# A change to a kernel

A Trainium2 kernel in Tile. Each change is traced through the code before it is run; then its result is given, and at the end why.

## The inputs

From the reference program:

~~~python
D_MODEL = 1024
BATCH = 1
SEQ = 512
DEPTH = 2
HEAD_DIM = 64
N_HEADS_TOTAL = D_MODEL // HEAD_DIM
A_Q_HEADS = N_HEADS_TOTAL // 4
A_KV_HEADS = max(1, A_Q_HEADS // 2)
B_HEADS = (N_HEADS_TOTAL - A_Q_HEADS) // 2
C_HEADS = N_HEADS_TOTAL - A_Q_HEADS - B_HEADS
A_Q_W = A_Q_HEADS * HEAD_DIM
A_KV_W = A_KV_HEADS * HEAD_DIM
B_W = B_HEADS * HEAD_DIM
C_W = C_HEADS * HEAD_DIM
MIX_W = A_Q_W + B_W + C_W
IN_COLS = A_Q_W + 2 * A_KV_W + 3 * B_W + 3 * C_W
GRID_W = 64
AXIAL_THETA = 10000.0
NA_ROWS_MAX = 8
NA_COLS = 16
C_BRANCHES = ((128, 1), (512, 4), (2048, 16))
ROPE_THETA = 500000.0
ROPE_DIMS = HEAD_DIM // 4
Q_BLOCK = 128
N_EXPERTS = 16
EC_CAPACITY = 2
D_FF_EXPERT = 1024
D_PLE = 256
EPS = 1e-6
NEG_INF = -1e30
kernel_name = "hybrid_parallel_heads_ec_moe_encoder"
_drawn_inputs = setup_inputs
def setup_inputs(seed: int = 0) -> dict:
    key = jax.random.key(seed)
    ks = jax.random.split(key, 20)
    f32 = jnp.float32
    nrm = lambda k, shape, sc: jax.random.normal(k, shape, f32) * sc
    gain = lambda k, shape: 1.0 + 0.05 * jax.random.normal(k, shape, f32)
    return {
        "x": nrm(ks[0], (BATCH, SEQ, D_MODEL), 1.0),
        "p": nrm(ks[1], (DEPTH, BATCH, SEQ, D_PLE), 1.0),
        "g_mix": gain(ks[2], (DEPTH, D_MODEL)),
        "w_in": nrm(ks[3], (DEPTH, D_MODEL, IN_COLS), D_MODEL ** -0.5),
        "qk_gain": gain(ks[4], (DEPTH, 3, 2, HEAD_DIM)),
        "na_bias": nrm(ks[5], (DEPTH, B_HEADS, 2 * NA_ROWS_MAX - 1, 2 * NA_COLS - 1), 0.1),
        "g_out": gain(ks[6], (DEPTH, MIX_W)),
        "w_out": nrm(ks[7], (DEPTH, MIX_W, D_MODEL), MIX_W ** -0.5),
        "g_ffn": gain(ks[8], (DEPTH, D_MODEL)),
        "w_router": nrm(ks[9], (DEPTH, D_MODEL, N_EXPERTS), D_MODEL ** -0.5),
        "w_gate": nrm(ks[10], (DEPTH, N_EXPERTS, D_MODEL, D_FF_EXPERT), D_MODEL ** -0.5),
        "w_up": nrm(ks[11], (DEPTH, N_EXPERTS, D_MODEL, D_FF_EXPERT), D_MODEL ** -0.5),
        "w_down": nrm(ks[12], (DEPTH, N_EXPERTS, D_FF_EXPERT, D_MODEL), D_FF_EXPERT ** -0.5),
        "g_ple": gain(ks[13], (DEPTH, D_MODEL)),
        "w_ple_gate": nrm(ks[14], (DEPTH, D_MODEL, D_MODEL), D_MODEL ** -0.5),
        "w_ple_proj": nrm(ks[15], (DEPTH, D_PLE, D_MODEL), D_PLE ** -0.5),
    }
def setup_inputs(seed=0):
    import zlib
    import numpy as np
    out = dict(_drawn_inputs(seed))
    spreads = {}
    factors = {'g_ple': 6.114}
    for name, (base, spread) in spreads.items():
        noise = np.random.default_rng([zlib.crc32(name.encode()), seed]).standard_normal(out[name].shape)
        drawn = base * np.exp(spread * noise) if base else spread * noise
        out[name] = __import__('jax').numpy.asarray(drawn.astype(out[name].dtype))
    for name, factor in factors.items():
        out[name] = (out[name] * factor).astype(out[name].dtype)
    return out
~~~

## The kernel

This version passes the check below. Parts that the changes do not touch are left out, as marked.

~~~python
from contextlib import ExitStack
import ml_dtypes
import numpy as np
import concourse.bass as bass
import concourse.tile as tile
from concourse import mybir
from concourse._compat import with_exitstack
from concourse.masks import make_identity
BF16 = mybir.dt.bfloat16
F32 = mybir.dt.float32
F32R = mybir.dt.float32r
U32 = mybir.dt.uint32
AF = mybir.ActivationFunctionType
ALU = mybir.AluOpType
AX = mybir.AxisListType
PSUM = bass.MemoryType.PSUM
DRAM = bass.MemoryType.DRAM
D = 1024
SEQ = 512
DEPTH = 2
IN_COLS = 2816
NE = 16
FF = 1024
DP = 256
EPS = 1e-6
BPAD = 16
NABIAS = 6 * 15 * 31
NEG = -1e30
SLOT = 2048
NSLOT = 18
IN_BLOCKS = (("cq", 1664, 384), ("ck", 2048, 384), ("cv", 2432, 384), ("a", 0, 512), ("bq", 512, 384),
             ("bk", 896, 384), ("bv", 1280, 384))
SET_EXP, SET_SILU, SET_SIG = "natural_log_exp_and_others", "silu_and_others", "sigmoid_and_others"
PACE = (1.0, 0.75, 0.8)
# ... lines 35 to 41 stand in the diff
    rows, cols = orig // 64, orig % 64
    def ang(pos, n, theta):
        inv = np.float32(theta) ** (-np.arange(0, n, 2, dtype=np.float32) / np.float32(n))
        return pos.astype(np.float32)[:, None] * inv[None, :].astype(np.float32)
    ar, ac, a1 = ang(rows, 32, 10000.0), ang(cols, 32, 10000.0), ang(orig, 16, 500000.0)
    cosa = np.concatenate([np.cos(ar), np.cos(ar), np.cos(ac), np.cos(ac)], 1)
    sina = np.concatenate([-np.sin(ar), np.sin(ar), -np.sin(ac), np.sin(ac)], 1)
    cosc = np.concatenate([np.cos(a1), np.cos(a1)], 1)
    sinc = np.concatenate([-np.sin(a1), np.sin(a1)], 1)
    def tiles(a):
        return a.astype(np.float32).reshape(4, 128, -1).transpose(1, 0, 2).reshape(128, -1)
    rope = np.concatenate([tiles(cosa), tiles(sina), tiles(cosc), tiles(sinc)], 1)
    dd = np.abs(orig[:, None] - orig[None, :])
    n = ((dd <= 64).astype(int) + ((dd % 4 == 0) & (dd <= 256)) + (dd % 16 == 0))
    logn = np.where(n > 0, np.log(np.maximum(n, 1)), NEG)
    maskb = []
    for i, kc0 in ((0, 0), (1, 8), (3, 32)):
        c = 16 * i + np.arange(128) // 8
        kc = kc0 + np.arange(256) // 8
        cs = np.clip(c - 8, 0, 48)
        ok = (kc[None, :] >= cs[:, None]) & (kc[None, :] < cs[:, None] + 16)
        maskb.append(np.where(ok, 0.0, NEG))
    p, f, t = np.arange(128)[:, None], np.arange(128)[None, :], np.arange(7)[None, :, None] - 3
    before = (f % 8 < p % 8)[:, None, :] | ((f % 8 == p % 8)[:, None, :] & (16 * t + (f // 8 - p // 8)[:, None, :] < 0))
# ... lines 66 to 69 left out
class Slots:
# ... lines 71 to 80 left out
    def want(self, key, loads):
        self.queue.append((key, loads))
# ... lines 83 to 116 left out
    def tile(self, i):
        self.free.remove(i)
        t = self.lent.get(i, self.pool).tile([128, SLOT], F32, tag=f"slot{i}", name=f"slot{i}", bufs=1)
        self.where[id(t)] = (i, t)
        return t
# ... lines 122 to 125 left out
    def give(self, *tiles):
        for t in tiles:
            self.free.append(self.where.pop(id(t))[0])
        self.pump()
class Side:
    def __init__(self):
        self.queue = []
        self.credit = 0.0
        self.pace = 1.0
    def start(self, items, pace):
        self.queue.extend(items)
        self.pace = pace
        self.credit = 0.0
    def step(self, cost):
        if not self.queue:
            return
        self.credit += cost * self.pace
        while self.queue and self.credit > 0:
            c, f = self.queue.pop(0)
            f()
            self.credit -= c
    def drain(self):
        while self.queue:
            self.queue.pop(0)[1]()
@with_exitstack
def trunk(ctx: ExitStack, tc: tile.TileContext, x, p, w_in, qk_gain, na_bias, w_out,
# ... lines 152 to 158 stand in the diff
    h = pool.tile([128, 4, D], F32, name="h")
    slots = Slots(nc, pool)
    side = Side()
    class Phase:
        def __init__(self, name, side="left"):
            self.cm = tc.tile_pool(name=name, bufs=1, side=side, reuse_waits="tile")
            self.pool = self.cm.__enter__()
        def tile(self, n, tag, bufs=1, p=128):
            return self.pool.tile([p, n], F32, tag=tag, name=tag, bufs=bufs)
        def close(self):
            self.cm.__exit__(None, None, None)
    bk = [pps.tile([128, 512], F32, name=f"bank{i}") for i in range(8)]
    MAIN, FREE = (0, 1, 2, 3), (4, 5, 6, 7)
    PAIRS = ((0, 1), (2, 3), (4, 5), (6, 7))
    def rows_ap(ap, i, c0=0, n=D):
        return bass.AP(tensor=ap.tensor, offset=ap.offset + 16 * i * D + c0,
                       ap=[[D, 16], [64 * D, 8], [1, n]])
    def plan(l):
        for name, c0, w in IN_BLOCKS:
            for hf in range(2):
                slots.want((l, name, hf),
                           [(lambda t, w=w: t[:, 0:4 * w].rearrange("q (k c) -> q k c", k=4),
                             w_in[l, 512 * hf:512 * hf + 512, c0:c0 + w].rearrange("(k q) c -> q k c", q=128))])
# ... lines 182 to 189 left out
        mat(("out",), w_out[l], (2, 3))
        slots.want((l, "out", 0),
                   [(lambda t, s=s: t[64 * s:64 * s + 64, :].rearrange("q (k f) -> q k f", k=2),
                     w_out[l, 128 * s:128 * s + 128, :].rearrange("(k q) f -> q k f", q=64)) for s in range(2)])
        mat(("out",), w_out[l], (1,))
        for e in range(0, NE, 2):
            if e == 2 * EMBED:
                chunks(("pp",), w_ple_proj[l])
            for name, w in (("g", w_gate), ("u", w_up), ("d", w_down)):
                for i in range(4):
                    for j in range(2):
                        slots.want((l, name, e + j, i), [(lambda t: t, w[l, e + j, i])])
        chunks(("ple",), w_ple_gate[l])
    ph = Phase("init")
    vrow = ph.tile(128, "vrow", p=64)
    S.dma_start(out=vrow, in_=gains)
    for l in range(depth):
        plan(l)
    nc.sync.dma_start(out=h[:, 0, :], in_=rows_ap(x, 0))
    slots.keep(NSLOT - 1)
    for t in range(1, 4):
        nc.sync.dma_start(out=h[:, t, :], in_=rows_ap(x, t))
    ident = pool.tile([128, 128], F32, name="ident")
# ... lines 213 to 219 stand in the diff
    st = pool.tile([128, 60], F32, name="st")
    def rsqrt(dst, ms, a, b):
        S.activation(a, ms, AF.Ln)
        S.activation(a, a, AF.Exp, scale=-0.5)
        V.scalar_tensor_tensor(b, a, -0.5, a, ALU.mult, ALU.mult)
        V.tensor_mul(b, b, ms)
        V.scalar_tensor_tensor(dst, b, 1.5, a, ALU.add, ALU.mult)
    ss4, ms4, ta4, tb4 = (st[:, 4 * i:4 * i + 4] for i in range(4))
    rtok = st[:, 16:20]
    rtok2 = st[:, 20:24]
    lsm = [st[:, 24 + 4 * i:28 + 4 * i] for i in range(3)]
    tokf = st[:, 36:44]
    gatec = st[:, 44:52]
    rslot = st[:, 52:60]
    def unused(n):
        return ph.pool.tile([128, D], BF16, tag="unused", name="unused", bufs=1)[:, 0:n]
    def square_sum(t):
        S.activation(unused(D), h[:, t, :], AF.Square, accum_out=ss4[:, t:t + 1])
    def rstd_chain():
        V.tensor_scalar(ms4, ss4, 1.0 / D, EPS, ALU.mult, ALU.add)
        rsqrt(rtok, ms4, ta4, tb4)
    live = [0]
    def split(src, n, c=None):
        if c is None:
            live[0] += 1
            c = ph.tile(1024, "ch", 4)
        hi, lo = c[:, 0:n], c[:, 512:512 + n]
        S.copy(hi.bitcast(F32R), src)
        G.tensor_tensor(lo.bitcast(F32R), src, hi, ALU.subtract)
        return hi.bitcast(F32R), lo.bitcast(F32R)
    def evac_split(hi, lo, b, g):
        S.activation(hi.bitcast(F32R), b, AF.Copy, scale=g)
        V.scalar_tensor_tensor(lo.bitcast(F32R), b, g, hi, ALU.mult, ALU.subtract)
    def four(t):
        return t.rearrange("q (j s) -> q j s", j=4)
    def tile_T(t, banks, hi, lo=None, g=None):
        for f in range(2):
# ... lines 257 to 263 stand in the diff
            if lo is None:
                if f == 0:
                    S.copy(four(hi[f])[:, :, c], four(b))
                else:
                    V.tensor_copy(four(hi[f])[:, :, c], four(b))
            else:
                for j in range(4):
                    evac_split(four(hi[f])[:, j, c], four(lo[f])[:, j, c], b[:, 128 * j:128 * j + 128], g(4 * f + j))
    class Project:
        def __init__(self, banks, n, lhs, wsrc, ks=range(8), lead=0, tail=2, pre=None, fin=None, used=None):
            self.banks, self.n, self.lhs, self.wsrc = banks, n, lhs, wsrc
            self.pre, self.fin, self.used = pre, fin, used
            self.ks = list(ks)
            nk = len(self.ks)
            tail = min(tail, nk)
            self.lead = lead
            self.order = [(i, t) for t in range(4) for i in range(lead)]
            self.order += [(i, t) for i in range(lead, nk - tail) for t in range(4)]
            self.order += [(i, t) for t in range(4) for i in range(nk - tail, nk)]
            self.parts = []
            self.given = 0
            self.begun = 0
        def give(self, parts):
            self.parts.extend(parts)
            self.given = len(parts)
        def ensure(self, upto):
            while len(self.parts) <= min(upto, len(self.ks) - 1) and live[0] < 4:
# ... lines 291 to 294 left out
                self.parts.append(split(src, self.n))
# ... lines 296 to 301 left out
        def run(self, at=None, nxt=None):
            at = {i: list(v) for i, v in (at or {}).items()}
# ... lines 304 to 309 left out
            for i, t in self.order:
                if i > begun:
                    self.ensure(i + 2)
                    begun = i
                    for f in at.pop(i, []):
# ... lines 315 to 319 left out
                b = bk[self.banks[t]][:, 0:self.n]
                a = self.lhs(0, k)[:, 128 * t:128 * t + 128].bitcast(F32R)
                c = self.lhs(1, k)[:, 128 * t:128 * t + 128].bitcast(F32R)
                mm(b, a, wh, start=seen[t] == 0, stop=False)
                mm(b, a, wl, start=False, stop=False)
                mm(b, c, wh, start=False, stop=seen[t] == nk - 1)
# ... lines 326 to 334 left out
            for i in sorted(at):
                for f in at[i]:
# ... lines 337 to 374 left out
    ph, pa = Phase("mix"), Phase("attention", "right")
    slots.keep(NSLOT - 3)
    layer = Layer(0)
    for l in range(depth):
# ... lines 379 to 381 left out
        sa = ph.tile(368, "sa")
# ... lines 383 to 400 left out
        wr = ph.tile(256, "wr").rearrange("q (k e) -> q k e", k=8)
# ... lines 402 to 410 left out
        def fin_qk(t):
            raw[t] = pa.tile(384, "raw", 4)
            S.copy(raw[t], bk[MAIN[t]][:, 0:384])
        def post_qk(nq, nk, gq, mode, par, dst):
# ... lines 415 to 420 left out
            rows = dict(raw)
            def stat(t):
                sq = pa.tile(384, "w")
                S.activation(sq[:, 0:w], rows[t][:, 0:w], AF.Square)
                V.tensor_reduce(ss[:, t, :], heads(sq[:, 0:w]), axis=AX.X, op=ALU.add)
            def chain():
                V.tensor_tensor(msv, ss, rtok2[:, :, None].to_broadcast([128, 4, nh]), ALU.mult)
# ... lines 428 to 432 left out
                V.tensor_tensor(rq, tv, rtok[:, :, None].to_broadcast([128, 4, nh]), ALU.mult)
            def norm(t):
                y = heads(rows[t][:, 0:w])
                V.tensor_tensor(y, y, rq[:, t, :, None].to_broadcast([128, nh, 64]), ALU.mult)
                for a, b, g in ((0, nq, gq), (nq, nh, gq + 1)):
                    if b > a and not (mode == "b" and b == nq):
                        V.tensor_tensor(y[:, a:b], y[:, a:b], gain[:, g, None, :].to_broadcast([128, b - a, 64]),
                                        ALU.mult)
                if mode == "a":
                    z = heads(pa.tile(384, "w")[:, 0:w])
                    for hf in range(2):
                        zo = z.rearrange("q a (x f d) -> q a x f d", x=2, f=2)[:, :, :, hf, :]
                        yi = y.rearrange("q a (x f d) -> q a x f d", x=2, f=2)[:, :, :, 1 - hf, :]
                        sv = sina[:, t].rearrange("q (x f d) -> q x f d", x=2, f=2)[:, :, hf, :]
                        V.tensor_tensor(zo, yi, sv[:, None].to_broadcast([128, nh, 2, 16]), ALU.mult)
                    V.tensor_tensor(y, y, cosa[:, t, None, :].to_broadcast([128, nh, 64]), ALU.mult)
                    V.tensor_tensor(y, y, z, ALU.add)
                elif mode == "c":
                    z = pa.tile(384, "w")[:, 0:16 * nh].rearrange("q (a d) -> q a d", d=16)
                    for hf in range(2):
                        V.tensor_tensor(z[:, :, 8 * hf:8 * hf + 8], y[:, :, 8 - 8 * hf:16 - 8 * hf],
                                        sinc[:, t, None, 8 * hf:8 * hf + 8].to_broadcast([128, nh, 8]), ALU.mult)
                    V.tensor_tensor(y[:, :, 0:16], y[:, :, 0:16],
                                    cosc[:, t, None, :].to_broadcast([128, nh, 16]), ALU.mult)
                    V.tensor_tensor(y[:, :, 0:16], y[:, :, 0:16], z, ALU.add)
# ... lines 458 to 464 stand in the diff
                else:
                    V.tensor_copy(d, four(b)[:, 0:nh // 2, :])
            return {0: [lambda: stat(0), lambda: stat(1)], 1: [lambda: stat(2), lambda: stat(3), chain],
                    2: [lambda: norm(0)], 3: [lambda: norm(1)], 4: [lambda: tr(0), lambda: norm(2)],
                    5: [lambda: tr(1), lambda: norm(3)], 6: [lambda: tr(2)], 7: [lambda: tr(3)]}
        def fin_v(c0, dst):
            n = dst.shape[2]
            return lambda t: S.activation(dst[:, t, :], bk[MAIN[t]][:, c0:c0 + n], AF.Copy, scale=rtok[:, t:t + 1])
        def stats_h():
            stats()
            V.tensor_tensor(rtok2, rtok, rtok, ALU.mult)
        def gains_h():
            tc.keep_in_program_order(V.tensor_tensor(gain[:, 3], gain[:, 2], gain[:, 3], ALU.mult))
            tc.keep_in_program_order(G.tensor_tensor(wr[:, :, 0:16], wr[:, :, 0:16], gcols[:, 2, l, :, None].to_broadcast([128, 8, 16]), ALU.mult))
        groups = {"c": (640, 384, 0), "a": (0, 256, 1), "b": (256, 384, 2)}
        mt, mts, og = {}, [], {}
        class Attention:
            SB = (4, 5)
            def __init__(self, kind, pairs, ptb):
                self.kind, self.pairs, self.ptb = kind, pairs, ptb
                self.units = []
                for pi in range(len(pairs)):
                    for hf in range(2):
                        for q in ((0,) if kind == "b" else (0, 1)):
                            for s in range(2):
                                self.units.append((2 * pi + hf, s, q))
                self.pw, self.ow = {}, {}
            def qk(self, n):
                hp, _, q = self.units[n]
                pr = self.pairs[hp // 2]
# ... lines 495 to 498 left out
                for t, k0, o, w in spans:
                    for s in range(2):
                        r = slice(64 * s, 64 * s + 64)
                        mm(bk[self.SB[s]][:, o:o + w], pr["q"][r, 128 * t:128 * t + 128], pr["k"][r, k0:k0 + w],
                           start=True, stop=True)
            def soft(self, n):
                hp, s, q = self.units[n]
                b = bk[self.SB[n % 2]]
                pp = self.pw[n] = pa.tile(512, "p", 3)
                parts = 2 if self.kind == "b" else 1
                i0 = parts * n % 32
                for i in range(parts):
                    w = 512 // parts
                    nm, ls = negm[:, i0 + i:i0 + i + 1], lsum[:, i0 + i:i0 + i + 1]
                    pv, sv = pp[:, w * i:w * i + w], b[:, w * i:w * i + w]
                    if self.kind == "a":
                        V.tensor_reduce(nm, sv, axis=AX.X, op=ALU.max, negate=True)
                        S.activation(pv, sv, AF.Exp, bias=nm, accum_out=ls)
                        continue
                    if self.kind == "b":
                        t = 2 * (hp % 2) + i
                        bias = bmt[(2 * (hp // 2) + s) % 2][:, 256 * (0, 1, 1, 2)[t]:256 * (0, 1, 1, 2)[t] + 256]
                    else:
                        bias = four(logn)[:, 2 * (hp % 2) + q, :]
                    V.tensor_tensor_reduce(pv, in0=sv, in1=bias, scale=-1.0, scalar=3e38, op0=ALU.add, op1=ALU.min,
                                           accum_out=nm)
                    S.activation(pv, pv, AF.Exp, bias=nm, scale=-1.0, accum_out=ls)
                r = rl[:, i0:i0 + parts]
                V.reciprocal(r, lsum[:, i0:i0 + parts])
                for i in range(parts):
                    pv = pp[:, w * i:w * i + w]
                    V.tensor_scalar(pv, pv, r[:, i:i + 1], None, ALU.mult)
                hd = 2 * (hp // 2) + s
                if self.kind == "b" and hp % 2 == 1 and hd + 2 < 6:
                    prep_b(hd + 2)
            def pt(self, hp, s):
                return self.ptb[(2 * hp + s) % 4]
            def tr(self, n):
                hp, s, q = self.units[n]
# ... lines 538 to 544 stand in the diff
                    dst = four(self.pt(hp, s))[:, :, 128 * q:128 * q + 128]
                if n % 2 == 0:
                    S.copy(dst, four(b))
                else:
                    V.tensor_copy(dst, four(b))
            def pv(self, hp):
                pr = self.pairs[hp // 2]
                b = bank()
                if self.kind == "b":
                    for i in range(2):
                        t = 2 * (hp % 2) + i
                        for c in range(2):
                            for s in range(2):
                                src = self.pt(hp, s)[:, 256 * i + 128 * c:256 * i + 128 * c + 128]
                                v0 = pr["v"][s]
                                if t in (0, 3):
                                    vv = vb[:, (t // 3) * 2 + c, v0:v0 + 64]
                                else:
                                    vv = vsh[t - 1 + c][:, v0:v0 + 64]
                                mm(b[64 * s:64 * s + 64, 128 * i:128 * i + 128], vv, src, start=c == 0, stop=c == 1)
                else:
                    vt = va if self.kind == "a" else vc
                    for c in range(4):
                        for s in range(2):
                            v0 = pr["v"][s]
                            mm(b[64 * s:64 * s + 64, 0:256], vt[:, c, v0:v0 + 64],
                               self.pt(hp, s)[:, 256 * c:256 * c + 256], start=c == 0, stop=c == 3)
                k = groups[self.kind][0] // 128 + pr["j"]
                if k not in mt:
                    if len(mt) % 2 == 0:
                        mts.append(slots.take())
                    u = four(mts[-1])
                    mt[k] = (u[:, 2 * (len(mt) % 2), :], u[:, 2 * (len(mt) % 2) + 1, :])
                if self.kind not in og:
                    og[self.kind] = ph.tile(512, "squares")
                c = slice(256 * (hp % 2), 256 * (hp % 2) + 256)
                evac_split(mt[k][0][:, c], mt[k][1][:, c], b[:, 0:256], gcols[:, 1, l, k:k + 1])
                if hp < 2:
                    S.activation(og[self.kind][:, c], b[:, 0:256], AF.Square)
                else:
                    sq = pa.tile(256, "ot")
                    S.activation(sq, b[:, 0:256], AF.Square)
                    G.tensor_tensor(og[self.kind][:, c], og[self.kind][:, c], sq, ALU.add)
            def scale(self):
# ... lines 589 to 591 left out
                for t in range(4):
                    mm(b[:, t:t + 1], og[self.kind][:, 128 * t:128 * t + 128], ones, start=True, stop=True)
                V.tensor_scalar(gms[:, sl], b[:, 0:4], 1.0 / w, EPS, ALU.mult, ALU.add)
                rsqrt(grs[:, sl], gms[:, sl], gta[:, sl], gtb[:, sl])
            def items(self, end=None, owed=None):
# ... lines 597 to 601 left out
                def add(n, c, f):
                    due.setdefault(n, []).append((c, f))
# ... lines 604 to 610 left out
                for n in range(nu + 3):
                    if n % 2 == 0 and n + 2 < nu:
                        res.append((0.9, lambda n=n: soft2(n + 2)))
                    if n < nu:
                        res.append((0.43, lambda n=n: self.tr(n)))
# ... lines 616 to 632 left out
        cqk.append(slots.take())
# ... lines 634 to 668 left out
        bqk.append(slots.take())
# ... lines 670 to 705 left out
        for i in range(3):
            S.dma_start(out=vsh[i][0:64, :], in_=vb[64:128, i, :])
            S.dma_start(out=vsh[i][64:128, :], in_=vb[0:64, i + 1, :])
        slots.keep(1)
        slots.give(*xs)
        def wo_at(hf):
            def at(k):
# ... lines 713 to 716 left out
            return at
        def residual(banks, hf, gn):
            def one(t):
                V.scalar_tensor_tensor(h[:, t, 512 * hf:512 * hf + 512], bk[banks[t]], grs[:, 4 * gn + t:4 * gn + t + 1],
                                       h[:, t, 512 * hf:512 * hf + 512], ALU.mult, ALU.add)
            return one
        def free_wo(ks):
            def used(k):
                if k in ks:
                    slots.done((l, "out", k // 2))
            return used
        def out_project(kind, ks, hf, banks, last=(), **kw):
            res = residual(banks, hf, groups[kind][2])
            fin = kw.pop("fin", None)
            def both(t):
                res(t)
                if fin:
                    fin(t)
            return Project(banks, 512, lambda part, k: mt[k][part], wo_at(hf), ks, tail=1, fin=both,
                           used=free_wo(last) if hf else None, **kw)
        hs = []
        rows = dram.tile([SEQ, D], F32, name=f"rows{l}")
        sh = ph.tile(8, "sh").rearrange("q (f t) -> q f t", f=2)
        def router_T(t, f):
            if not hs:
                hs.extend(slots.take() for _ in range(2))
# ... lines 743 to 749 stand in the diff
            else:
                S.copy(dst, four(b))
            S.activation(unused(512), h[:, t, 512 * f:512 * f + 512], AF.Square,
                         accum_out=sh[:, f, t:t + 1])
        def router_mm(t):
            for k in range(8):
                mm(bk[0][32 * t:32 * t + 32, 0:128], wr[:, k, :], four(hs[k // 4])[:, k % 4, 128 * t:128 * t + 128],
                   start=k == 0, stop=k == 7, tile_position=(0, 32 * t))
        def free_b(n):
            if n > 11:
                slots.give(*bqk, bias["vbt"], *bias["tiles"], *ptx)
        def tail(t):
            G.dma_start(out=rows[128 * t:128 * t + 128, :], in_=h[:, t, :])
            if t > 0:
                router_T(t - 1, 1)
            if t > 1:
                router_mm(t - 2)
        group["b"] = Attention("b", six(*bqk), [ptx[0][:, 512 * i:512 * i + 512] for i in range(4)])
        side.start(group["b"].items(free_b, group["a"].scale), PACE[2])
        po = [out_project("c", (5, 6, 7), 0, MAIN), out_project("c", (5, 6, 7), 1, MAIN, last=(7,)),
              out_project("a", (0, 1), 0, MAIN), out_project("a", (0, 1), 1, MAIN, last=(1,)),
              out_project("b", (2, 3, 4), 0, MAIN),
              out_project("b", (2, 3, 4), 1, FREE, last=(3, 4), fin=tail)]
# ... lines 773 to 782 left out
        po[5].run({i: [lambda t=t: router_T(t, 0) for t in ((0, 1), (2,), (3,))[i]] for i in range(3)})
        router_T(3, 1)
        router_mm(2)
        router_mm(3)
        slots.give(*mts)
        if stop == "attn":
            break
        V.tensor_scalar(sh[:, 0], sh[:, 0], 1.0 / D, EPS, ALU.mult, ALU.add)
        V.scalar_tensor_tensor(ms4, sh[:, 1], 1.0 / D, sh[:, 0], ALU.mult, ALU.add)
        rsqrt(rtok, ms4, ta4, tb4)
        ph.close()
        phT = Phase("pt")
        pos = phT.tile(64, "pos").rearrange("q (t e) -> q t e", t=4)
        tgv = phT.tile(72, "tgv").rearrange("q (t c) -> q t c", t=4)
        aff = tgv[:, :, 2:18]
        phX = Phase("lent")
        slots.lend(phX.pool, NLENT)
        ph = Phase("moe")
        slots.give(*hs)
        slots.keep(0)
        G.iota(tgv[:, :, 0], pattern=[[128, 4]], base=0, channel_multiplier=1,
               allow_small_or_imprecise_dtypes=True)
        iot = ph.tile(64, "iot")
# ... lines 806 to 812 stand in the diff
        V.tensor_tensor(aff, aff, rtok[:, :, None].to_broadcast([128, 4, 16]), ALU.mult)
        S.activation(aff, aff, AF.Exp)
        V.tensor_reduce(lsm[1], aff, axis=AX.X, op=ALU.add)
        V.reciprocal(lsm[2], lsm[1])
        V.tensor_tensor(aff, aff, lsm[2][:, :, None].to_broadcast([128, 4, 16]), ALU.mult)
        tc.keep_in_program_order(S.preload_act_table_set(SET_SILU))
        G.tensor_copy(tgv[:, :, 1], rtok)
        xt, ohg, xg = {}, {}, {}
        ids = ph.pool.tile([128, NE // 2], U32, name="ids")
        def rank(g, then=None):
# ... lines 823 to 832 stand in the diff
                    V.scalar_tensor_tensor(ph.pool.tile([128, 512], BF16, tag="less", name="less", bufs=2),
                                           bk[6 + j], aff[:, t, e:e + 1], order[:, 128 * (3 - t):128 * (3 - t) + 512],
                                           ALU.subtract, ALU.is_gt, accum_out=pos[:, t, e:e + 1])
                if then:
                    then(t)
        def begin(g, x):
            ohg[g] = ph.tile(512, "oh").rearrange("q (t e s) -> q t e s", t=4, e=2)
            xt[g] = x.rearrange("q (k s) -> q k s", k=8)
        def pick(g, t):
            V.tensor_tensor(ohg[g][:, t], iot[:, None, :].to_broadcast([128, 2, 64]),
# ... lines 843 to 851 stand in the diff
            V.tensor_copy(rslot[:, g:g + 1], bk[7][:, 1:2])
# ... lines 853 to 862 stand in the diff
                    take(g, k, t, bk[b][:, 128 * i:128 * i + 128])
            for i, k in enumerate(ks):
                S.activation(xt[g][:, k, :], bk[b][:, 128 * i:128 * i + 128], AF.Copy, scale=gcols[:, 2, l, k:k + 1])
        def choose(g):
            rank(g)
# ... lines 868 to 882 stand in the diff
                if k % 2 == 0:
                    S.activation(x[:, k, :], b, AF.Copy, scale=gcols[:, 2, l, k:k + 1])
                else:
                    V.tensor_scalar(x[:, k, :], b, gcols[:, 2, l, k:k + 1], None, ALU.mult)
        def expert_mm(banks, lhs, e, name, at=None):
            for i in range(4):
                for f in (at or {}).get(i, ()):
                    f()
                ws = [slots.get((l, name, e + j, i)).rearrange("q (k f) -> q k f", k=2) for j in range(2)]
                for kk in range(2):
                    k = 2 * i + kk
                    for c in range(2):
                        for j in range(2):
                            mm(bk[banks[c]][64 * j:64 * j + 64, :], lhs(j, k), ws[j][:, kk, 512 * c:512 * c + 512],
                               start=k == 0, stop=k == 7)
                for j in range(2):
                    slots.done((l, name, e + j, i))
        def slot_onehot(g, two):
            oh = ph.tile(512, "oh")
            if two:
                oh = oh.bitcast(F32R)
            for i in range(8):
                V.tensor_scalar(oh[:, 64 * i:64 * i + 64], iot, 64.0 * i, tokf[:, g:g + 1], ALU.add, ALU.is_equal)
            return oh
        def combine(oh, y, ts_=range(4), banks=(4, 5, 6)):
            for t in ts_:
                for c in range(2):
                    b = bk[banks[(2 * t + c) % len(banks)]]
                    for i, v in enumerate(y):
                        mm(b, oh[:, 128 * t:128 * t + 128], v[:, c], start=i == 0, stop=i == len(y) - 1)
                    V.tensor_tensor(h[:, t, 512 * c:512 * c + 512], h[:, t, 512 * c:512 * c + 512], b, ALU.add)
# ... lines 914 to 920 stand in the diff
            n = 0
            for t in range(4):
                for f in range(2):
                    b = bk[4 + n % 3]
                    n += 1
                    for k in range(2):
                        mm(b, pT[:, k, 128 * t:128 * t + 128], wp[:, k, 512 * f:512 * f + 512],
                           start=k == 0, stop=k == 1)
                    S.copy(ppv(t, f), b)
            slots.done((l, "pp", 0))
        def halves(t):
            return t.rearrange("q (c n) -> q c n", c=2)
        def ready(k):
            if k % 2 == 0:
                S.activation(xt[0][:, k, :], bk[2 + k][:, 0:128], AF.Copy, scale=gcols[:, 2, l, k:k + 1])
            else:
                V.tensor_scalar(xt[0][:, k, :], bk[2 + k][:, 0:128], gcols[:, 2, l, k:k + 1], None, ALU.mult)
        def first(t):
            pick(0, t)
            for k in range(4 if t < 3 else 2):
                take(0, k, t, bk[2 + k][:, 0:128])
        def second():
# ... lines 943 to 948 stand in the diff
        ready(1)
        prev = None
# ... lines 951 to 979 stand in the diff
                    return pps_[t // 2][:, 1024 * (t % 2) + 512 * f:1024 * (t % 2) + 512 * f + 512]
                ple_proj()
                slots.give(px)
# ... lines 983 to 997 stand in the diff
                pT = px[:, 1024:2048].rearrange("q (k s) -> q k s", k=2)
                for t in range(4):
                    nc.sync.dma_start(out=pin[:, t, :],
                                in_=bass.AP(tensor=p.tensor, offset=p.offset + l * SEQ * DP + 16 * t * DP,
                                            ap=[[DP, 16], [64 * DP, 8], [1, DP]]))
            oh = slot_onehot(pr, True)
            y = [halves(ph.tile(1024, n)).bitcast(F32R) for n in ("hid", "xg")]
            for c in range(2):
                S.activation(y[0][:, c], bk[4 + c], AF.Copy, scale=gatec[:, pr:pr + 1])
# ... lines 1007 to 1012 stand in the diff
            break
        def wg_at(hf):
            def at(k):
                if not slots.has((l, "ple", k // 2)):
                    return None
                w = slots.get((l, "ple", k // 2))
                return w.rearrange("q (k f) -> q k f", k=2)[:, k % 2, 512 * hf:512 * hf + 512]
            return at
        wt = slots.take()
        first = [split(wg_at(0)(k), 512, wt[:, 1024 * k:1024 * k + 1024]) for k in range(2)]
        combine(*prev, (0, 1), MAIN)
        es = [slots.take() for _ in range(4)]
        last = l == depth - 1
        def pre_e(t):
            if t in (1, 2):
                combine(*prev, (t + 1,), MAIN)
            tile_T(t, PAIRS[3 - t % 2], es[0:2], es[2:4], lambda k: gcols[:, 3, l, k:k + 1])
        pre_e(0)
        pre_e(1)
        combine(*prev, (3,), MAIN)
        ph.close()
        slots.unlend()
# ... lines 1035 to 1037 left out
        ph, pa = Phase("mix"), Phase("attention", "right")
# ... lines 1039 to 1044 left out
        def stats_e():
            stats()
            tc.keep_in_program_order(S.preload_act_table_set(SET_SIG))
        def gate(banks, hf):
            def one(t):
                g = pa.tile(512, "p", 3)
                S.activation(g, bk[banks[t]], AF.Sigmoid, scale=rtok[:, t:t + 1])
# ... lines 1052 to 1057 left out
        def fin_e(t):
            g1(t)
            if t == 3:
                tc.keep_in_program_order(S.preload_act_table_set(SET_EXP))
# ... lines 1062 to 1073 left out
    if stop:
        if ph:
            ph.close()
# ... lines 1077 to 1082 left out
    else:
        ph.close()
# ... lines 1085 to 1088 left out
def layout(inputs):
    arrays = {n: np.ascontiguousarray(inputs[n]) for n in _INS}
    arrays["na_bias"] = np.pad(arrays["na_bias"][:, :, ::-1, ::-1].reshape(DEPTH, NABIAS), ((0, 0), (BPAD, BPAD)))
    w = arrays["w_in"].copy()
# ... lines 1093 to 1104 left out
def kernel(**inputs):
# ... lines 1106 to 1109 left out
    for name, a in layout(inputs).items():
        arrays[f"in_{name}_dram"] = a
        args.append(nc.dram_tensor(f"in_{name}_dram", a.shape, mybir.dt.from_np(a.dtype), kind="ExternalInput").ap())
    for i, (shape, dtype) in enumerate(_OUTS):
        args.append(nc.dram_tensor(f"out_{i}_dram", shape, mybir.dt.from_np(np.dtype(dtype)),
# ... lines 1115 to 1119 left out
~~~

## The check

Each version is built for the chip and then run in the instruction-level simulator with its race detector on. The run must end, and the outputs must be finite and agree with the reference within bounds. A version can fail by a data race, a semaphore race, a deadlock, NaN or inf, wrong values, a read of memory that it has not written, or a refusal by the build. The simulator fills memory that was never written with NaN and refuses most reads of bytes that still belong to an earlier tile. Tile gives a tile its slot at its first write; tiles of one tag take their slots in the order in which the code first writes them, while other ready work may be reordered; a deadlock over slots is found when the kernel is built.

## Change 1, to the kernel above

~~~diff
--- before.py
+++ after.py
@@ -35,7 +35,7 @@
 BIAS_AT = 5
 KEEP = (9, 3, 2, 4)
 NEARLY, NLENT = 3, 2
-EMBED = 4
+EMBED = 5
 def host_constants():
     tp = np.arange(SEQ)
     orig = (tp % 8) * 64 + tp // 8
@@ -152,7 +152,15 @@
           w_router, w_gate, w_up, w_down, w_ple_gate, w_ple_proj, gains, cst_rope, cst_logn, cst_maskb, cst_order, out, depth=DEPTH, stop=None):
     nc = tc.nc
     V, S, G, T = nc.vector, nc.scalar, nc.gpsimd, nc.tensor
-    mm = T.matmul
+    pinned = [False]
+    def placed(m):
+        if pinned[0]:
+            tc.keep_in_program_order(m)
+        return m
+    def mm(*a, **k):
+        return placed(T.matmul(*a, **k))
+    def transpose(*a):
+        return placed(T.transpose(*a))
     pool = ctx.enter_context(tc.tile_pool(name="sb", bufs=1))
     pps = ctx.enter_context(tc.tile_pool(name="ps", bufs=1, space=PSUM))
     dram = ctx.enter_context(tc.tile_pool(name="dram", bufs=1, space=DRAM))
@@ -213,7 +221,7 @@
     make_identity(nc, ident)
     S.preload_act_table_set(SET_EXP)
     gcols = pool.tile([128, 4, 2, 8], F32, name="gcols")
-    T.transpose(bk[7][:, 0:64], vrow, ident[0:64, 0:64])
+    transpose(bk[7][:, 0:64], vrow, ident[0:64, 0:64])
     V.tensor_copy(gcols.rearrange("q a l k -> q (a l k)"), bk[7][:, 0:64])
     ph.close()
     order = pool.tile([128, 896], BF16, name="order")
@@ -257,7 +265,7 @@
             b = bk[banks[f]]
             for j in range(4):
                 k = 4 * f + j
-                T.transpose(b[:, 128 * j:128 * j + 128], h[:, t, 128 * k:128 * k + 128], ident)
+                transpose(b[:, 128 * j:128 * j + 128], h[:, t, 128 * k:128 * k + 128], ident)
         for f in range(2):
             b = bk[banks[f]]
             c = slice(128 * t, 128 * t + 128)
@@ -458,7 +466,7 @@
             def tr(t):
                 b = bank()
                 for j in range(nh // 2):
-                    T.transpose(b[:, 128 * j:128 * j + 128], rows[t][:, 128 * j:128 * j + 128], ident)
+                    transpose(b[:, 128 * j:128 * j + 128], rows[t][:, 128 * j:128 * j + 128], ident)
                 d = four(dst)[:, 0:nh // 2, 128 * t:128 * t + 128]
                 if t % 2 == 0:
                     S.copy(d, four(b)[:, 0:nh // 2, :])
@@ -538,7 +546,7 @@
                 b = bank()
                 pp = self.pw.pop(n)
                 for c in range(4):
-                    T.transpose(b[:, 128 * c:128 * c + 128], pp[:, 128 * c:128 * c + 128], ident)
+                    transpose(b[:, 128 * c:128 * c + 128], pp[:, 128 * c:128 * c + 128], ident)
                 if self.kind == "b":
                     dst = four(self.pt(hp, s)[:, 0:512])
                 else:
@@ -743,7 +751,7 @@
             b = bk[1 + (t + f) % 3]
             for j in range(4):
                 k = 4 * f + j
-                T.transpose(b[:, 128 * j:128 * j + 128], h[:, t, 128 * k:128 * k + 128], ident)
+                transpose(b[:, 128 * j:128 * j + 128], h[:, t, 128 * k:128 * k + 128], ident)
             dst = four(hs[f])[:, :, 128 * t:128 * t + 128]
             if (t + f) % 2:
                 V.tensor_copy(dst, four(b))
@@ -806,7 +814,7 @@
         G.iota(iot, pattern=[[1, 64]], base=0, channel_multiplier=0, allow_small_or_imprecise_dtypes=True)
         lg = ph.tile(512, "oh")[:, 0:128]
         V.tensor_copy(lg, bk[0][:, 0:128])
-        T.transpose(bk[5][:, 0:128], lg, ident)
+        transpose(bk[5][:, 0:128], lg, ident)
         logit = bk[5][:, 0:128].rearrange("q (t e) -> q t e", t=4)[:, :, 0:16]
         V.tensor_reduce(lsm[0], logit, axis=AX.X, op=ALU.max)
         V.tensor_tensor(aff, logit, lsm[0][:, :, None].to_broadcast([128, 4, 16]), ALU.subtract)
@@ -823,10 +831,7 @@
             for j in range(2):
                 e = 2 * g + j
                 for t in range(4):
-                    m = T.transpose(bk[6 + j][:, 128 * t:128 * t + 128], aff[:, t, e:e + 1].to_broadcast([128, 128]),
-                                    ident)
-                    if g == 1:
-                        tc.keep_in_program_order(m)
+                    transpose(bk[6 + j][:, 128 * t:128 * t + 128], aff[:, t, e:e + 1].to_broadcast([128, 128]), ident)
             for t in range(4):
                 for j in range(2):
                     e = 2 * g + j
@@ -843,9 +848,7 @@
                             pos[:, t, 2 * g:2 * g + 2, None].to_broadcast([128, 2, 64]), ALU.is_equal)
         def number(g):
             for t in range(4):
-                m = mm(bk[7][:, 0:18], ohg[g][:, t].rearrange("q e s -> q (e s)"), tgv[:, t], start=t == 0, stop=t == 3)
-                if g == 0:
-                    tc.keep_in_program_order(m)
+                mm(bk[7][:, 0:18], ohg[g][:, t].rearrange("q e s -> q (e s)"), tgv[:, t], start=t == 0, stop=t == 3)
             V.tensor_copy(tokf[:, g:g + 1], bk[7][:, 0:1])
             if g > 0:
                 V.tensor_copy(ids[:, g:g + 1], bk[7][:, 0:1])
@@ -853,10 +856,7 @@
             for j in range(2):
                 V.tensor_copy(gatec[64 * j:64 * j + 64, g:g + 1], bk[7][64 * j:64 * j + 64, 2 + 2 * g + j:3 + 2 * g + j])
         def take(g, k, t, b):
-            m = mm(b, h[:, t, 128 * k:128 * k + 128], ohg[g][:, t].rearrange("q e s -> q (e s)"), start=t == 0,
-                   stop=t == 3)
-            if g == 0:
-                tc.keep_in_program_order(m)
+            mm(b, h[:, t, 128 * k:128 * k + 128], ohg[g][:, t].rearrange("q e s -> q (e s)"), start=t == 0, stop=t == 3)
         def fetch(g, ks, b):
             for i, k in enumerate(ks):
                 for t in range(4):
@@ -868,15 +868,15 @@
             ohg[g] = ph.tile(512, "oh").rearrange("q (t e s) -> q t e s", t=4, e=2)
             for t in range(4):
                 pick(g, t)
+        def bring(g):
             number(g)
-        def bring(g):
             xg[g] = ph.tile(1024, "xg")
             G.indirect_dma_start(out=xg[g], out_offset=None, in_=rows[:, :],
                                  in_offset=bass.IndirectOffsetOnAxis(ap=ids[:, g:g + 1], axis=0))
         def turn(g, banks):
             x = xt[g] = ph.tile(1024, "xt").rearrange("q (k s) -> q k s", k=8)
             for k in range(8):
-                T.transpose(bk[banks[k // 4]][:, 128 * (k % 4):128 * (k % 4) + 128], xg[g][:, 128 * k:128 * k + 128],
+                transpose(bk[banks[k // 4]][:, 128 * (k % 4):128 * (k % 4) + 128], xg[g][:, 128 * k:128 * k + 128],
                             ident)
             for k in range(8):
                 b = bk[banks[k // 4]][:, 128 * (k % 4):128 * (k % 4) + 128]
@@ -914,7 +914,7 @@
         def embed():
             for k in range(2):
                 for t in range(4):
-                    T.transpose(bk[6 + k][:, 128 * t:128 * t + 128], pin[:, t, 128 * k:128 * k + 128], ident)
+                    transpose(bk[6 + k][:, 128 * t:128 * t + 128], pin[:, t, 128 * k:128 * k + 128], ident)
                 S.copy(pT[:, k, :], bk[6 + k])
         def ple_proj():
             wp = slots.get((l, "pp", 0)).rearrange("q (k f) -> q k f", k=2)
@@ -943,6 +943,7 @@
             for k in (2, 3):
                 take(0, k, 3, bk[2 + k][:, 0:128])
                 ready(k)
+        pinned[0] = True
         begin(0, ph.tile(1024, "xt"))
         rank(0, first)
         ready(0)
@@ -951,29 +952,31 @@
         last_pair = NE // 2 - 1
         for pr in range(NE // 2):
             e = 2 * pr
-            at = {1: [second, lambda: fetch(0, (4, 5), 2)], 2: [lambda: fetch(0, (6, 7), 3)]}
             if prev:
-                at = {1: [lambda: combine(*prev)]}
+                at = {1: [lambda: combine(*prev, (0, 1))], 2: [lambda: combine(*prev, (2, 3))]}
                 if pr < last_pair:
-                    at[2] = [lambda: bring(pr + 1)]
+                    at[2].append(lambda: bring(pr + 1))
+            else:
+                at = {1: [second, lambda: fetch(0, (4, 5), 2)],
+                      2: [lambda: fetch(0, (6, 7), 3), lambda: number(0), lambda: choose(1)]}
             expert_mm((0, 1), lambda j, k: xt[pr][:, k, 64 * j:64 * j + 64], e, "g", at)
             hid = halves(ph.tile(1024, "hid"))
-            if pr == 0:
-                number(0)
             for c in range(2):
                 S.activation(hid[:, c], bk[c], AF.Silu, scale=rslot[:, pr:pr + 1])
-            if pr == 0:
-                choose(1)
-                bring(1)
-            elif pr + 2 <= last_pair:
-                choose(pr + 2)
-            expert_mm((2, 3), lambda j, k: xt[pr][:, k, 64 * j:64 * j + 64], e, "u")
+            expert_mm((2, 3), lambda j, k: xt[pr][:, k, 64 * j:64 * j + 64], e, "u",
+                      {} if prev else {1: [lambda: bring(1)]})
             for c in range(2):
                 V.scalar_tensor_tensor(hid[:, c], bk[2 + c], rslot[:, pr:pr + 1], hid[:, c], ALU.mult, ALU.mult)
-            if pr == 0:
-                choose(2)
-            if pr < last_pair:
-                turn(pr + 1, (7, 6))
+            if 0 < pr < last_pair:
+                turn(pr + 1, (4, 5))
+            for c in range(2):
+                for j in range(4):
+                    transpose(bk[c][:, 128 * j:128 * j + 128], hid[:, c, 128 * j:128 * j + 128], ident)
+            hdt = ph.tile(1024, "hid").rearrange("q (k s) -> q k s", k=8)
+            for c in range(2):
+                S.copy(hdt[:, 4 * c:4 * c + 4, :], bk[c].rearrange("q (k s) -> q k s", k=4))
+            if pr + 2 <= last_pair:
+                choose(pr + 2)
             if pr == EMBED:
                 embed()
                 def ppv(t, f):
@@ -983,15 +986,10 @@
             if pr == last_pair:
                 slots.layer = l + 1
                 slots.keep(5 if l == depth - 1 else 9)
-            for c in range(2):
-                for j in range(4):
-                    T.transpose(bk[c][:, 128 * j:128 * j + 128], hid[:, c, 128 * j:128 * j + 128], ident)
-            hdt = ph.tile(1024, "hid").rearrange("q (k s) -> q k s", k=8)
-            for c in range(2):
-                S.copy(hdt[:, 4 * c:4 * c + 4, :], bk[c].rearrange("q (k s) -> q k s", k=4))
             if pr == EMBED - 1:
                 slots.keep(3)
-            expert_mm((4, 5), lambda j, k: hdt[:, k, 64 * j:64 * j + 64], e, "d")
+            expert_mm((4, 5), lambda j, k: hdt[:, k, 64 * j:64 * j + 64], e, "d",
+                      {} if pr else {3: [lambda: turn(1, (2, 3))]})
             if pr == EMBED - 1:
                 px, *pps_ = [slots.take() for _ in range(3)]
                 pin = px[:, 0:1024].rearrange("q (t c) -> q t c", t=4)
@@ -1007,6 +1005,7 @@
                 V.scalar_tensor_tensor(y[1][:, c], bk[4 + c], gatec[:, pr:pr + 1], y[0][:, c].bitcast(F32),
                                        ALU.mult, ALU.subtract)
             prev = (oh, y)
+        pinned[0] = False
         tc.keep_in_program_order(S.preload_act_table_set(SET_EXP))
         if stop == "moe":
             combine(*prev)
~~~

### Trace

**Step 1. Hunks in order.**
- `EMBED` goes from 4 to 5. It moves the `("pp",)` load in `plan`, the `slots.take()` trio and `embed`/`ple_proj`.
- `mm` and `transpose` become wrappers. While `pinned[0]` is true, every matmul and transpose goes through `tc.keep_in_program_order`.
- Seven hunks rename `T.transpose` to `transpose` (gcols, `tile_T`, two `tr`, `router_T`, `lg`, `embed`). Operands are unchanged.
- `rank`, `number` and `take` lose their own conditional pins. Banks 6, 7 and 2 to 5 are unchanged.
- `number(g)` moves from the end of `choose(g)` to the start of `bring(g)`. It touches `ohg[g]` (tag "oh"), bank 7, `tokf`, `ids`, `rslot`, `gatec`. `turn` uses the wrapper.
- `pinned[0] = True` comes before `begin(0, ...)`.
- The pair loop: `combine` is split into tiles (0,1) and (2,3). `bring`, `choose` and `turn` move, and `turn` now uses banks (4,5), or (2,3) for group 1. The `hid` transposes move up.
- `pinned[0] = False` follows the loop.

**Step 2. Wrapper.** Is anything used before it exists? `pinned`, `placed`, `mm` and `transpose` are defined at the head of `trunk`, before the first `transpose(bk[7][:, 0:64], ...)`. `placed` returns `m`, and the removed code already passed such a result to `keep_in_program_order`. Operands are the same, so legality does not change. Closed.

**Step 3. EMBED.** With 5, `plan` queues "pp" before e=10, which is pair 5. `px, *pps_` are taken after the down projection of pair 4, and `embed` runs in pair 5. All three uses share the constant, so the order of wants and gets agrees. The pool state over slots rests partly on omitted `Slots` lines.

**Step 4. Pair 0, gate matmuls.** Are xt chunks ready in time?
- i=0 uses k=0,1, from `ready(0)` and `ready(1)`.
- i=1 first runs `second` (k=2,3) and `fetch(0,(4,5),2)`.
- i=2 first runs `fetch(0,(6,7),3)`, then `number(0)` and `choose(1)`, then uses k=4,5. i=3 uses k=6,7.

Each chunk is emitted before its reader. `rslot[:,0]` is written by `number(0)`, before the Silu that reads it. Closed by that order.

**Step 5. Tag "oh", first trips.** `Phase.tile(self, n, tag, bufs=1, p=128)` passes `bufs=bufs`. Every "oh" request is `ph.tile(512, "oh")`: `lg`, `begin`, `choose`, `slot_onehot`. So the tag has one slot, and a new tile's first write waits until all accessors of the previous tile are done.
- `lg` is read by the transpose to bank 5, then released.
- `ohg[0]` is read by the takes in `first`, `second`, `fetch`, and last by `number(0)`.
- `ohg[1]` is written by `pick(1, t)` in `choose(1)`, emitted after `number(0)`. Its reader `number(1)` is in `bring(1)`, at i=1 of pair 0's up matmuls. No "oh" tile comes between, so this part holds.

**Step 6. Tag "oh", end of pair 0.** Does the next user also find the slot free? After the `hdt` copies, `if pr + 2 <= last_pair: choose(pr + 2)` runs `choose(2)`. It does `rank(2)`, takes "oh" for `ohg[2]`, and `pick(2, t)` fills it. Formerly `choose` ended in `number(g)`, so the last reader of `ohg[2]` was emitted at once. Now it is not.

Then the down matmuls of pair 0 are emitted, then `oh = slot_onehot(pr, True)`. That takes a new "oh" tile, S0, first written by `V.tensor_scalar(oh[:, 64*i...], ...)`. By tag order S0 follows `ohg[2]`, so its write waits for `ohg[2]`'s release, hence for `number(2)`.

**Step 7. Where is `number(2)`?** In pair 1, `prev` is set, so
`at = {1: [combine(*prev, (0, 1))], 2: [combine(*prev, (2, 3))]}` and `at[2].append(lambda: bring(pr + 1))`.
The emission order on TensorE is therefore: gate i=0; combine tiles 0,1; gate i=1; combine tiles 2,3; `bring(2)`, which opens with the four matmuls of `number(2)`.

`combine` does `mm(b, oh[:, 128 * t:128 * t + 128], v[:, c], ...)`, with `oh` being S0. So:
- combine(0,1) waits for S0's data;
- S0's first write waits for the release of `ohg[2]`;
- that release waits for `number(2)`;
- `number(2)` is pinned behind combine(0,1), because `pinned[0]` is true throughout the loop.

This is a cycle.

**Step 8. Could anything break it?** Could `slot_onehot(0)` be written ahead of `pick(2)`? The code writes `pick(2)` first, and tiles of one tag keep that order. Could `number(2)` be moved ahead? Without the pin the scheduler could hoist it, since its inputs are `ohg[2]`, `tgv` and bank 7, but `placed` pins it together with the combine matmuls. Could "oh" have a second slot? No call passes `bufs`, and `self.pool.tile(..., bufs=bufs)` carries 1. Could a release happen before the late reader? A tile's release depends on all accessors, and `number(2)` reads `ohg[2]` as its stationary operand. None of these opens the cycle.

A middle trip repeats it: in pair 3, `choose(5)` fills "oh", `slot_onehot(3)` follows, and `number(5)` comes in pair 4 after the combines that need S3. In pairs 6 and 7 no `choose` runs, so the last trips are free of it.

**Step 9. Tags "xg", "xt", "hid".** `xg[1]` is gathered in pair 0's up stage and read by `turn(1,(2,3))` at down i=3, before `y[1]` takes the slot. `xg[2]` comes after combine(2,3), the last reader of `y[1]`. `xt[1]` is written after the up matmuls of pair 0 have read `xt[0]`. `hid` goes to `hdt` after the transposes, then to `y[0]` after the down matmuls, and the next `hid` comes after both combines. These are acyclic.

**Step 10. Banks.** `turn(pr+1,(4,5))` follows both combines on 4, 5, 6, whose results VectorE reads into `h`; Tile orders same-bank pairs. `turn(1,(2,3))` follows VectorE's read of banks 2 and 3 into `hid`. `bk[7]` of `number` is read before the next `rank` writes it. The Trainium skill's PSUM page warns that two engines on one bank and quadrant collide, but dependencies cover each pair here. No numeric fault appears in the split combine: tiles (0,1) and (2,3) are each added once.

**Step 11. Weighing.** The one fault found is the single-slot "oh" cycle among `pick(2)`, `slot_onehot(0)`, `combine` and `number(2)`. It holds on every schedule that respects tag order and the pin, and a cycle over slots is met when the kernel is built, before any value could be wrong. The forecast is a deadlock; the remaining doubt is how strictly the pin binds matmuls to one another.

Verdict before the run: it deadlocks (chance of passing: 5 in 100).

### Result

The version deadlocked.

~~~text
DeadlockException: Deadlock detected!
Tile oh_3109 (needed by I-3110, InstTensorScalarPtr from kernel.py::905) is waiting for a slot of tag 'oh' (without tag= or offset=, a tile's tag is its name) of pool 'moe' (bufs=1); all of that tag's slots are held by oh_3039.
Tile slot6_3156 (needed by I-3157, InstDMACopy from kernel.py::104) is waiting for a slot of tag 'slot6' (without tag= or offset=, a tile's tag is its name) of pool 'sb' (bufs=1); all of that tag's slots are held by slot6_2865.
Tile slot8_3158 (needed by I-3159, InstDMACopy from kernel.py::104) is waiting for a slot of tag 'slot8' (without tag= or offset=, a tile's tag is its name) of pool 'sb' (bufs=1); all of that tag's slots are held by slot8_2922.
Tile slot0_3193 (needed by I-3194, InstDMACopy from kernel.py::104) is waiting for a slot of tag 'slot0' (without tag= or offset=, a tile's tag is its name) of pool 'sb' (bufs=1); all of that tag's slots are held by slot0_2924.
Tile slot16_3195 (needed by I-3196, InstDMACopy from kernel.py::104) is waiting for a slot of tag 'slot16' (without tag= or offset=, a tile's tag is its name) of pool 'sb' (bufs=1); all of that tag's slots are held by slot16_2934.
Tile slot14_3205 (needed by I-3206, InstDMACopy from kernel.py::104) is waiting for a slot of tag 'slot14' (without tag= or offset=, a tile's tag is its name) of pool 'sb' (bufs=1); all of that tag's slots are held by slot14_2936.
Tile slot10_3207 (needed by I-3208, InstDMACopy from kernel.py::104) is waiting for a slot of tag 'slot10' (without tag= or offset=, a tile's tag is its name) of pool 'sb' (bufs=1); all of that tag's slots are held by slot10_2949.
Tile slot9_3220 (needed by I-3221, InstDMACopy from kernel.py::104) is waiting for a slot of tag 'slot9' (without tag= or offset=, a tile's tag is its name) of pool 'sb' (bufs=1); all of that tag's slots are held by slot9_2951.
[cut]
~~~

## Trying a fix

Steps 5 to 8 already found this cycle. `oh_3109`, needed by I-3110, an `InstTensorScalarPtr` as in `slot_onehot`, waits for the one slot of 'oh', held by `oh_3039`, here `ohg[2]`. The listed waits of weight loads likely follow from it; the message is cut. A repair must put `number(2)` before `slot_onehot(0)`.

~~~diff
--- before.py
+++ after.py
@@ -870,5 +870,4 @@
                 pick(g, t)
         def bring(g):
-            number(g)
             xg[g] = ph.tile(1024, "xg")
             G.indirect_dma_start(out=xg[g], out_offset=None, in_=rows[:, :],
@@ -965,5 +964,5 @@
                 S.activation(hid[:, c], bk[c], AF.Silu, scale=rslot[:, pr:pr + 1])
             expert_mm((2, 3), lambda j, k: xt[pr][:, k, 64 * j:64 * j + 64], e, "u",
-                      {} if prev else {1: [lambda: bring(1)]})
+                      {} if prev else {1: [lambda: number(1), lambda: bring(1)]})
             for c in range(2):
                 V.scalar_tensor_tensor(hid[:, c], bk[2 + c], rslot[:, pr:pr + 1], hid[:, c], ALU.mult, ALU.mult)
@@ -999,4 +998,6 @@
                                 in_=bass.AP(tensor=p.tensor, offset=p.offset + l * SEQ * DP + 16 * t * DP,
                                             ap=[[DP, 16], [64 * DP, 8], [1, DP]]))
+            if pr + 2 <= last_pair:
+                number(pr + 2)
             oh = slot_onehot(pr, True)
             y = [halves(ph.tile(1024, n)).bitcast(F32R) for n in ("hid", "xg")]
~~~

Each `number(pr + 2)` now follows the down matmuls of its pair and precedes `slot_onehot(pr, True)`, so the last reader of `ohg` no longer waits behind a combine. Group 1 keeps its order. No tile or byte is added. Bank 7 is free there, since VectorE's reads in `rank` come before it and, in pair 5, `embed` has copied it out. The remaining risk is a second fault hidden by the first, such as weight slots around the moved `EMBED`, whose bookkeeping is partly left out. Chance of passing: 80 in 100.

The patched version passed the check.

The run confirms that the cycle is gone and that no second fault shows in the check; the patched version was not run on a chip. The patch cures the fault. "A repair must put `number(2)` before `slot_onehot(0)`" is too strong: a second "oh" slot would also break the wait, if it fits, and so would `number(2)` written in pair 1 ahead of `combine(*prev, (0, 1))`, since only the pinned order before that combine closes the cycle. Neither was run. Given up is `number(g)` behind the combines for groups 2 to 7: pinned, it now precedes the next pair's gate matmuls.

## Why change 1 failed

The deciding rule comes from the code and the text of the check: "oh" has `bufs=1`, its tiles are first written in the written order, and pinned matmuls keep theirs. The last reader of the tile in the slot therefore has to come before any pinned matmul that needs the next tile of the tag. Before the change, `choose` ended in `number(g)`, so the last reader of `ohg[g]` was written before `slot_onehot` asked for the slot.

On a chip. The build stops while the instructions are being ordered, so no program exists and nothing reaches a chip.

The trace in hindsight. The forecast was right. Steps 6 and 7 decided it and hold. Step 3 rested partly on omitted `Slots` lines and said so, but its count of three uses of `EMBED` is short: `slots.keep(3)` under `if pr == EMBED - 1:` moves with the constant too. Step 11 doubted how strictly the pin binds; the deadlock agrees with a binding pin, but a version without the pin was not run. Steps 9 and 10 found no fault in the other tags and the banks, and the patched version, which keeps those tiles and banks, passes.

To carry over. When a change moves the last reader of a single-slot tile to a later stage, list the next request of that tag and check whether, in pinned order, the reader now stands behind an instruction that needs the new tile.
